# A change to a kernel

A Trainium2 kernel in raw Bass. Each change is traced through the code before it is run; then its result is given, and at the end why.

## The inputs

From the reference program:

~~~python
D_MODEL = 1024
BATCH = 1
SEQ = 512
DEPTH = 2
DEC_BATCH = 8
DEC_SEQ = 16
PAST_LEN = 512
CHUNK = 64
MIX_WIDTH = D_MODEL
RET_HEADS = 4
RET_HEAD_DIM = 64
RET_WIDTH = RET_HEADS * RET_HEAD_DIM
FOX_HEADS = 8
FOX_HEAD_DIM = 64
FOX_WIDTH = FOX_HEADS * FOX_HEAD_DIM
CONV_DIM = MIX_WIDTH - RET_WIDTH - FOX_WIDTH
CONV_W = 3
FFN_CONV_W = 3
D_FF = 256 * ((8 * D_MODEL // 3 + 255) // 256)
FOX_QBLOCK = 128
ROPE_BASE = 10000.0
NORM_EPS = 1e-6
PROJ_SIZES = (RET_WIDTH,) * 4 + (FOX_WIDTH,) * 3 + (FOX_HEADS,) + (CONV_DIM,) * 3
PROJ_DIM = sum(PROJ_SIZES)
kernel_name = "hybrid_streaming_retention_fox_conv"
_drawn_inputs = setup_inputs
def setup_inputs(seed: int = 0) -> dict:
    key = jax.random.key(seed)
    ks = jax.random.split(key, 24)
    f32 = jnp.float32
    nrm = lambda k, shape, sc: jax.random.normal(k, shape, f32) * sc
    return {
        "x_prompt": nrm(ks[0], (BATCH, SEQ, D_MODEL), 1.0),
        "x_sample": nrm(ks[1], (DEC_BATCH, DEC_SEQ, D_MODEL), 1.0),
        "cache_fox_k": nrm(ks[2], (DEPTH, DEC_BATCH, PAST_LEN, FOX_HEADS, FOX_HEAD_DIM), 1.0),
        "cache_fox_v": nrm(ks[3], (DEPTH, DEC_BATCH, PAST_LEN, FOX_HEADS, FOX_HEAD_DIM), 1.0),
        "cache_fox_logf": jax.nn.log_sigmoid(jax.random.uniform(ks[4], (DEPTH, DEC_BATCH, PAST_LEN, FOX_HEADS), f32, 1.0, 6.0)),
        "state_ret": nrm(ks[5], (DEPTH, DEC_BATCH, RET_HEADS, RET_HEAD_DIM, RET_HEAD_DIM), 0.3),
        "state_conv": nrm(ks[6], (DEPTH, DEC_BATCH, CONV_W - 1, CONV_DIM), 1.0),
        "state_ffn_conv": nrm(ks[7], (DEPTH, DEC_BATCH, FFN_CONV_W - 1, D_FF), 1.0),
        "norm_mix": 1.0 + nrm(ks[8], (DEPTH, D_MODEL), 0.02),
        "w_in": nrm(ks[9], (DEPTH, D_MODEL, PROJ_DIM), D_MODEL ** -0.5),
        "ret_gn_gain": 1.0 + nrm(ks[10], (DEPTH, RET_WIDTH), 0.02),
        "fox_q_gain": 1.0 + nrm(ks[11], (DEPTH, FOX_HEADS, FOX_HEAD_DIM), 0.02),
        "fox_k_gain": 1.0 + nrm(ks[12], (DEPTH, FOX_HEADS, FOX_HEAD_DIM), 0.02),
        "fox_f_bias": jax.random.uniform(ks[13], (DEPTH, FOX_HEADS), f32, 1.0, 6.0),
        "conv_w": nrm(ks[14], (DEPTH, CONV_W, CONV_DIM), CONV_W ** -0.5),
        "w_out": nrm(ks[15], (DEPTH, MIX_WIDTH, D_MODEL), MIX_WIDTH ** -0.5),
        "norm_ffn": 1.0 + nrm(ks[16], (DEPTH, D_MODEL), 0.02),
        "w_gate": nrm(ks[17], (DEPTH, D_MODEL, D_FF), D_MODEL ** -0.5),
        "w_up": nrm(ks[18], (DEPTH, D_MODEL, D_FF), D_MODEL ** -0.5),
        "ffn_conv_w": nrm(ks[19], (DEPTH, FFN_CONV_W, D_FF), FFN_CONV_W ** -0.5),
        "w_down": nrm(ks[20], (DEPTH, D_FF, D_MODEL), D_FF ** -0.5),
    }
def setup_inputs(seed=0):
    import zlib
    import numpy as np
    out = dict(_drawn_inputs(seed))
    spreads = {}
    factors = {'ret_gn_gain': 6.532, 'fox_q_gain': 8.0, 'fox_k_gain': 2.873}
    for name, (base, spread) in spreads.items():
        noise = np.random.default_rng([zlib.crc32(name.encode()), seed]).standard_normal(out[name].shape)
        drawn = base * np.exp(spread * noise) if base else spread * noise
        out[name] = __import__('jax').numpy.asarray(drawn.astype(out[name].dtype))
    for name, factor in factors.items():
        out[name] = (out[name] * factor).astype(out[name].dtype)
    return out
~~~

## The kernel

This version passes the check below. Parts that the changes do not touch are left out, as marked.

~~~python
from contextlib import ExitStack
import numpy as np
import concourse.bass as bass
from concourse import mybir
F32 = mybir.dt.float32
F32R = mybir.dt.float32r
BF16 = mybir.dt.bfloat16
ACT = mybir.ActivationFunctionType
ALU = mybir.AluOpType
X = mybir.AxisListType.X
P = 128
D = 1024
KT = D // P
SEQ, NB, NS, PAST = 512, 8, 16, 512
NTOK = SEQ + NB * NS
TT = NTOK // P
TP = SEQ // P
TS = TP
DEPTH = 2
# ... lines 20 to 27 left out
HALF = NTOK // 2
# ... lines 29 to 34 left out
SLOTS = 3
FL, CC, CH, CB, WO, G0 = 4, 22, 24, 26, 28, 36
C0 = 2
SLABS = G0 + 4 + 6 * (PAIRS - 1) + 2
LOOP0 = G0 + 4
DLAST = SLABS - 2
# ... lines 41 to 90 left out
class Banks:
# ... lines 92 to 97 left out
        assert key not in self.jobs
# ... lines 99 to 102 left out
        for _, bank in jobs:
            per[bank] += 1
        self.per = per
        for key, bank in jobs:
# ... lines 107 to 111 left out
        bank, before, per = self.jobs[key]
        v = l * self.n[bank] + (before + 1)
        return v if per is None else v + it * per[bank]
    def bank(self, key):
        return self.jobs[key][0]
    def wait_room(self, eng, key, l, it=None):
        eng.wait_ge(self.free[self.bank(key)], self.count(key, l, it))
    def wait_full_before(self, eng, key, l, it=None):
        eng.wait_ge(self.full[self.bank(key)], self.count(key, l, it) - 1)
    def wait_full(self, eng, key, l, it=None):
        eng.wait_ge(self.full[self.bank(key)], self.count(key, l, it))
    def wait_taken(self, eng, key, l, it=None):
        eng.wait_ge(self.free[self.bank(key)], self.count(key, l, it) + 1)
    def wait_all_taken(self, eng, keys, l):
        last = {self.bank(key): key for key in sorted(keys, key=lambda key: self.jobs[key][1])}
        for key in last.values():
# ... lines 128 to 158 left out
RING = (2, 3, 4, 5, 6, 7, 8, 0, 1)
# ... lines 160 to 238 left out
        for key, b in batch_jobs(n):
# ... lines 240 to 252 left out
    for key, b in end_jobs():
# ... lines 254 to 256 left out
def build(nc, a):
    with ExitStack() as ctx:
        sems = {}
        def sem(name):
            sems[name] = ctx.enter_context(nc.semaphore(name))
            return sems[name]
        bank = [ctx.enter_context(nc.psum_tensor(f"bank{i}", [P, 512], F32)) for i in range(8)]
        B = Banks([sem(f"full{i}") for i in range(8)], [sem(f"free{i}") for i in range(8)])
# ... lines 265 to 293 left out
        whi = own("whi", [P, SLOTS, 1024], F32R)
        wlo = own("wlo", [P, SLOTS, 1024], F32R)
# ... lines 296 to 321 left out
        (fqT, fkT, fv, h11, h12, guhi, gulo, gact, t2h, t2l, s1, s2) = region(
            [("fqT", [P, 4, NTOK], F32), ("fkT", [P, 4, NTOK], F32), ("fv", [P, TT, FW], F32)],
            [("h11", [P, 4, HALF], F32), ("h12", [P, 4, HALF], F32)],
            [("guhi", [P, 2, NTOK], F32R), ("gulo", [P, 2, NTOK], F32R), ("gact", [P, 2, NY], F32),
# ... lines 326 to 353 left out
        (xn, t1h, t1l, tA, n2, n1, ptr, rso, qw, pf, k0, ps, pTs, ob) = region(
# ... lines 355 to 361 left out
            [("ps", [P, 2, 640], F32), ("pTs", [P, 2, 640], F32), ("ob", [P, 2, P], F32)])
# ... lines 363 to 371 left out
        def part(hi, s):
            main, extra = (whi, xhi) if hi else (wlo, xlo)
# ... lines 374 to 392 left out
        y_stored = sem("y_stored")
        pool_const = sem("pool_const")
        sel_ready = sem("sel_ready")
        raw_in = [sem(f"raw_in{i}") for i in range(SLOTS)]
        up1_in = sem("up1_in")
        hi_split = sem("hi_split")
        lo_split = sem("lo_split")
        slab_used = sem("slab_used")
# ... lines 401 to 406 stand in the diff
        lc_in = sem("lc_in")
        dec_in = sem("dec_in")
        s0_in = sem("s0_in")
# ... lines 410 to 415 stand in the diff
        h_hi = sem("h_hi")
        fl_z = sem("fl_z")
        fl_e = sem("fl_e")
        lf_ready = sem("lf_ready")
        lcd_ready = sem("lcd_ready")
        nct_ready = sem("nct_ready")
# ... lines 422 to 469 left out
        def mark(first, n, key):
            for s_ in range(first, first + n - 1):
                used_index[s_] = len(used_index)
            final[first + n - 1] = key
# ... lines 474 to 477 left out
        for first, k in ((CC, "cc_"), (CH, "ch_"), (CB, "cb_")):
            mark(first, 2, (k, 1, 1))
# ... lines 480 to 496 left out
        def slot(n):
            return n % SLOTS
# ... lines 499 to 501 left out
        def wait_loaded(eng, n, l):
            s = slot(n)
            eng.wait_ge(raw_in[s], 16 * (l * LOADS[s] + (n // SLOTS + 1 if n < LOOP0 else LOADS[s])))
        def wait_loaded_loop(eng, j, l, it):
# ... lines 506 to 508 left out
            s = slot(LOOP0 + j)
            eng.wait_ge(raw_in[s], it * (16 * PER_TURN[s]) + 16 * (l * LOADS[s] + UNTIL_LOOP[s] + 1 + j // 3))
        def nth(n, l, more=1):
            return l * EVENTS + (n if n < DLAST else EV_LAST + n - DLAST) + more
# ... lines 513 to 525 left out
        def forget_raw(n):
            return raw[:, slot(n), 0:width(n)].rearrange("p (k n) -> p k n", k=4)
# ... lines 528 to 535 left out
        def _(sp):
# ... lines 537 to 540 left out
            def load(n, l, src, at_event=None):
# ... lines 542 to 546 left out
                dst = raw[:, slot(n), 0:width(n)].rearrange("p (k n) -> p k n", k=src.shape[1])
                sp.dma_start(dst, src).then_inc(raw_in[slot(n)], 16)
# ... lines 549 to 566 left out
            def down_src(l, it, c):
                v = a["w_down"][bass.ds(l, 1), bass.ds(it * 256, 256) if it is not None else
                                slice((PAIRS - 1) * 256, DFF), :]
# ... lines 570 to 590 left out
            for l in range(DEPTH):
# ... lines 592 to 637 left out
                for t in range(TT):
                    sp.wait_ge(fn_ready, l * (2 * TT) + TT + t + 1)
                    if t < TP:
                        dst = a["p_fox_k"][bass.ds(l, 1)].rearrange("o b s h d -> (o b s) (h d)")[t * P:(t + 1) * P, :]
                    else:
                        dst = a["s_fox_k"][bass.ds(l, 1)].rearrange("o b s h d -> (o b s) (h d)")
                    sp.dma_start(dst, n2[:, t % 2, :]).then_inc(k_stored[t % 2], 16)
# ... lines 645 to 697 left out
                for c, e in ((0, 8), (1, 13)):
                    load(DLAST + c, l, down_src(l, None, c), (e, PAIRS - 2))
                if l + 1 < DEPTH:
# ... lines 701 to 710 left out
                for k_, (p_, s_), c0, c1 in ((0, ("p_conv", "s_conv"), 0, CW), (1, ("p_ffn", "s_ffn"), CW, CW + DFF)):
                    sp.dma_start(a[p_][bass.ds(l, 1)].rearrange("o b w c -> (o b w) c"), lrows[0:2, c0:c1]).then_inc(stores, 16)
                    sp.dma_start(a[s_][bass.ds(l, 1)].rearrange("o b w c -> (o b w) c"), lrows[2:18, c0:c1]).then_inc(stores, 16)
                if l + 1 < DEPTH:
                    sp.wait_ge(stores, l * (16 * STORES) + 16 * STORES)
                    wait_k_stored(sp, TT - 2, l)
# ... lines 717 to 736 stand in the diff
            pool.memset(small[:, :], 0.0)
            pool.drain().then_inc(pool_const, 1)
            def rsqrt(ss, var, rs, n, scale, done):
                pool.tensor_scalar(col(var, n), col(ss, n), scale, EPS, ALU.mult, ALU.add)
                pool.drain()
# ... lines 742 to 747 left out
            for l in range(DEPTH):
# ... lines 749 to 799 left out
                def queries(b, u):
                    for par in range(2):
                        dst = qbd[64 * par:64 * par + 64, u, :].rearrange("p (c s) -> p c s", c=4)[:, :, 16 * par:16 * par + 16]
                        src = fqT[64 * par:64 * par + 64, :, SEQ + NS * b:SEQ + NS * b + NS]
                        pool.tensor_copy(dst, src)
# ... lines 805 to 837 left out
                def weight_sums(kind, it, before):
# ... lines 839 to 842 left out
                    for name, out, x_, y_, op in (("S1", s1, quarter(kind, "A21"), quarter(kind, "A22"), ALU.add),
# ... lines 844 to 871 left out
        def _(act):
            split_to = [0]
            def split(n, l):
# ... lines 875 to 878 left out
                act.activation(whi[:, slot(n), 0:width(n)], raw[:, slot(n), 0:width(n)], ACT.Copy).then_inc(hi_split, 1)
            def upto(n, l):
                while split_to[0] <= n:
                    if split_to[0] >= SLOTS or l == 0:
                        wait_used(act, split_to[0] - SLOTS, l)
                    elif split_to[0] == 0:
                        B.wait_full(act, ("u", "loop", "a4"), l - 1, PAIRS - 2)
                    else:
                        B.wait_full(act, ("d", "end", split_to[0] - 1, TT - 1), l - 1)
                    split(split_to[0], l)
                    split_to[0] += 1
# ... lines 890 to 910 left out
            def down_hi(c, l, it):
                wait_loaded_loop(act, 2 + c, l, it)
                act.activation(whi[:, c, :], raw[:, slot(LOOP0 + 2 + c), :], ACT.Copy).then_inc(hi_split, 1)
            def norm(which, l, splits):
# ... lines 915 to 920 left out
                def second_half(t):
                    c0 = max(HALF - t * P, 0)
                    for g, out in enumerate((h12, h22)):
                        B.wait_taken(act, ("hT", which, t, g), l)
                        ins = act.activation(out[:, :, t * P + c0 - HALF:(t + 1) * P - HALF],
                                             bank[B.bank(("hT", which, t, g))][:, :].rearrange("p (k n) -> p k n", k=4)[:, :, c0:],
                                             ACT.Copy)
                    ins.then_inc(h_full, 1)
                for t in range(TT + 1):
                    if l == 0 and which == 0 and t == 1:
                        rounded(0)
                        upto(1, l)
                    if t < TT:
                        act.wait_ge(x_in[t], 16)
                        act.wait_ge(x_done, l * (2 * TT) + (which * TT + TT + t + 1))
                        if t >= 2:
                            B.wait_full(act, ("hT", which, t - 2, 1), l)
# ... lines 938 to 948 stand in the diff
            act.dma_start(vb[0:1, 0, 0:2, :].rearrange("p k n -> p (k n)"), a["norm_mix"][bass.ds(0, 1)]).then_inc(gains_in, 16)
            act.wait_ge(pool_const, 1)
            act.activation(xn[:, 1, 0:1], mhalf[:, 0:1], ACT.Square)
            for l in range(DEPTH):
                split_to[0] = 0
                def evac(key, out, l, it=None, view=None):
# ... lines 955 to 962 left out
                upto(FL + 1, l)
                evac("taps", taps[:, :, :], l, view=lambda b: b[:, 0:NCT * NTAP].rearrange("p (c n) -> p c n", c=NCT))
                upto(C0 + 4, l)
                for half in range(2):
                    evac(("fl", half), flr[:, half * HALF:(half + 1) * HALF], l, view=lambda b: b[0:2 * FH, 0:HALF])
                upto(C0 + 6, l)
# ... lines 969 to 973 left out
                def turned(name, dst, n, l):
                    for t in range(TT):
                        if name == "rt" and t == TT - 1:
                            for t_ in range(2):
                                silu_tile(t_)
                        evac((name, t), dst[:, :, t * P:(t + 1) * P], l, view=quad)
                        if t in (0, 1, 3):
                            upto(n + t - t // 3, l)
# ... lines 982 to 989 left out
                upto(C0 + 10, l)
# ... lines 991 to 993 left out
                upto(C0 + 11, l)
                act.wait_ge(gn_d, l + 1)
                act.activation(gnsq[:, :, :], gnd[:, :, :], ACT.Square).then_inc(gn_sq, 1)
                for c in (2, 3):
                    k_ = C0 + 4 * c + 3
                    upto(k_ + 2, l)
                    for t in range(TT):
# ... lines 1001 to 1005 left out
                        if t == 1:
                            upto(k_ + 3, l)
                    turned(*(("qT", fqT) if c == 2 else ("kT", fkT)), k_ + 4, l)
                k_ = C0 + 19
                for t in range(TT):
                    evac(("c", 4, t), fv[:, t, :], l)
                    if t == 1:
                        upto(k_ + 3, l)
# ... lines 1014 to 1023 left out
                upto(k_ + 4, l)
# ... lines 1025 to 1028 left out
                upto(WO - 1, l)
# ... lines 1030 to 1037 left out
                for n in range(NU + 3):
# ... lines 1039 to 1052 left out
                    if n < NU:
# ... lines 1054 to 1065 left out
                        if n in (2, 4, 8):
                            upto(WO + (2, 4, 8).index(n), l)
# ... lines 1068 to 1073 left out
                def step(n):
# ... lines 1075 to 1079 left out
                    if n < NB:
                        act.wait_ge(smax, l * NB + n + 1)
                        o = SB + 8 * (n % 2)
                        for key, c0, n_, acc in ((("ss", n), 0, 512, 3), (("sn", n), 512, P, 4)):
                            act.activation(ps[:, n % 2, c0:c0 + n_], bank[B.bank(key)][:, 0:n_], ACT.Exp, bias=col(o + 2),
# ... lines 1085 to 1089 left out
                upto(G0 - 1, l)
                norm(1, l, {0: G0, 3: G0 + 1, 4: G0 + 2})
                def gate(*parts):
                    for ft, half in parts:
                        key = ("g", "pro", ft, half)
                        B.wait_full(act, key, l)
                        for c0, c1, t0 in token_pieces(half):
                            src = bank[B.bank(key)][:, c0:c1]
# ... lines 1098 to 1100 left out
                            else:
                                ins = act.activation(gpad[:, ft, 2 + t0:2 + t0 + c1 - c0], src, ACT.Copy)
# ... lines 1103 to 1135 left out
                def copied(kind, name, it):
# ... lines 1137 to 1139 left out
                    for c0, c1, t0 in token_pieces(half):
                        src = bank[B.bank(key)][:, c0:c1]
# ... lines 1142 to 1145 left out
                        else:
                            out = gpad[:, ft, 2 + t0:2 + t0 + c1 - c0] if kind == "g" else gu[:, ft, t0:t0 + c1 - c0]
                            ins = act.activation(out, src, ACT.Copy)
                    ins.then_inc(B.free[B.bank(key)], 1)
                def pair(it, further, first=False):
                    act.wait_ge(glast, it + (l * PAIRS + 1))
                    copied("g", "a1", it)
                    if first:
                        copied("g", "c1", it)
                        copied("g", "a2", it)
                    act.wait_ge(gu_done, it + (l * PAIRS + 1))
                    act.activation(guhi[:, :, :], gu[:, :, :], ACT.Copy).then_inc(gu_hi, 1)
                    if not first:
                        copied("g", "c1", it)
                    B.wait_full(act, ("g", "loop", "c1"), l, it)
                    down_hi(1, l, it)
                    if not first:
# ... lines 1163 to 1175 left out
                    if further:
# ... lines 1177 to 1180 left out
                        copied("u", "c1", it)
# ... lines 1182 to 1187 left out
                    else:
                        copied("u", "a1", it)
                        copied("u", "c1", it)
                        B.wait_full(act, ("u", "loop", "a2"), l, it)
                        split(DLAST, l)
                        copied("u", "a2", it)
                        B.wait_full(act, ("u", "loop", "a3"), l, it)
                        split(DLAST + 1, l)
                pair(0, True, first=True)
# ... lines 1197 to 1200 left out
                act.activation(guhi[:, 0, :], gu[:, 0, :], ACT.Copy).then_inc(gu_hi_end, 1)
                act.wait_ge(gu_done, l * PAIRS + PAIRS)
                act.activation(guhi[:, 1, :], gu[:, 1, :], ACT.Copy).then_inc(gu_hi_end, 1)
# ... lines 1204 to 1208 left out
        def _(dve):
            split_to = [0]
            def split(n, l):
# ... lines 1212 to 1216 left out
                s_, w_ = slot(n), width(n)
                dve.tensor_tensor(wlo[:, s_, 0:w_], raw[:, s_, 0:w_], whi[:, s_, 0:w_].bitcast(F32),
                                  ALU.subtract).then_inc(lo_split, 1)
            def upto(n, l):
                while split_to[0] <= n:
                    split(split_to[0], l)
                    split_to[0] += 1
            def part_lo(kind, i, l, it):
                name = WINO[i][1]
                dve.wait_ge(hi_split, event(wino_event(kind, i), l, it))
                s_ = wino_block(kind, i)
                src = by_k(sums[name][:, :]) if name in sums else quarter(kind, name)
                dve.tensor_tensor(by_k(part(False, s_)), src, by_k(part(True, s_).bitcast(F32)),
                                  ALU.subtract).then_inc(lo_split, 1)
            def down_lo(c, l, it):
                dve.wait_ge(hi_split, event(7 + c, l, it))
                dve.tensor_tensor(wlo[:, c, :], raw[:, slot(LOOP0 + 2 + c), :], whi[:, c, :].bitcast(F32),
# ... lines 1234 to 1236 left out
            def norm(which, l, splits, before=lambda t: None):
# ... lines 1238 to 1244 left out
                for t in range(TT + 1):
                    if which == 0 or t != TP - 1:
                        before(t)
                    if l == 0 and which == 0 and t == 1:
                        remainder(0)
                        upto(1, l)
# ... lines 1251 to 1269 left out
                    if t in splits:
                        upto(splits[t], l)
            def heads(ap, n=FH):
                return ap.rearrange("p (h d) -> p h d", h=n)
            def add_last(t, l):
                for c in range(2):
                    key = ("d", "end", c, t)
                    B.wait_full(dve, key, l)
# ... lines 1278 to 1283 stand in the diff
                for r0 in (64, 96):
                    dve.drain()
                    dve.tensor_tensor(small[:, 536:544], small[:, 536:544], ident[:, r0:r0 + 8], ALU.add)
                dve.drain()
                dve.tensor_copy(sel[:, :, :], small[:, 536:544].unsqueeze(2).to_broadcast([P, FH, P])).then_inc(sel_ready, 1)
            dve.wait_ge(gains_spread, 1)
# ... lines 1290 to 1292 left out
            dve.wait_ge(pool_const, 1)
            for l in range(DEPTH):
                split_to[0] = 0
                def complete_last(t):
                    for t_ in (0, 1) if t == 0 else range(t + 1, min(t + 2, TT)):
                        add_last(t_, l - 1)
# ... lines 1299 to 1302 left out
                upto(C0 + 5, l)
# ... lines 1304 to 1307 left out
                for t in range(TT):
# ... lines 1309 to 1329 left out
                    dve.tensor_tensor(nv[:, :, 1, :], tav[:, :, 1, :], tb[:, :, 1, :], ALU.add).then_inc(rot_ready, 1)
                    if t in (0, 3):
                        upto(C0 + 6 + t // 3, l)
                upto(C0 + 9, l)
# ... lines 1334 to 1337 left out
                dve.tensor_tensor(lf[:, :, :], bank[B.bank("flT")][:, 0:40].rearrange("p (t h) -> p t h", t=TT),
                                  fbias[:, :].unsqueeze(1).to_broadcast([P, TT, FH]), ALU.add).then_inc(B.free[B.bank("flT")], 1)
# ... lines 1340 to 1363 left out
                dve.tensor_tensor(st[:, 1, :], st[:, 0, :], chunk_of[1], ALU.add)
                dve.drain()
                dve.tensor_tensor(st[:, 2, :], st[:, 1, :], chunk_of[2], ALU.add)
                dve.drain()
                dve.tensor_tensor(pst[:, :, :].rearrange("p c n -> p (c n)"), st[:, 2, :], chunk_of[3],
                                  ALU.add).then_inc(B.free[B.bank("rst")], 1)
# ... lines 1370 to 1372 left out
                upto(C0 + 10, l)
# ... lines 1374 to 1385 left out
                for hp in range(2):
                    key = f"rds{hp}"
                    dve.scalar_tensor_tensor(out=s0[:, hp, :], in0=s0[:, hp, :], scalar=K("g16")[:, hp:hp + 1],
                                             in1=bank[B.bank(key)][:, :], op0=ALU.mult,
                                             op1=ALU.add).then_inc(B.free[B.bank(key)], 1)
# ... lines 1391 to 1393 left out
                for hp in range(2):
                    key = ("ro", hp)
                    B.wait_full(dve, key, l)
                    dve.tensor_reduce(by_pair(col(GS, 16), hp),
                                      bank[B.bank(key)][:, :].rearrange("p (t r d) -> p t r d", t=TP, r=2), X, ALU.add)
                B.wait_full(dve, "rsoT", l)
                dve.tensor_reduce(col(GS + 16, 4), bank[B.bank("rsoT")][:, 0:4 * HD].rearrange("p (g d) -> p g d", g=4), X, ALU.add)
# ... lines 1401 to 1413 left out
                upto(C0 + 11, l)
                dve.wait_ge(gn_sq, l + 1)
                dve.tensor_reduce(col(GV, 20), gnsq[:, :, :], X, ALU.add).then_inc(gn_v, 1)
                upto(C0 + 12, l)
# ... lines 1418 to 1423 left out
                for c in (2, 3):
                    i = c - 2
                    k_ = C0 + 4 * c + 3
                    upto(k_ + 2, l)
                    gain = fqg if c == 2 else fkg
                    for t in range(TT + 1):
                        if t < TT:
                            dve.wait_ge(fsq, l * (2 * TT) + i * TT + t + 1)
                            dve.tensor_reduce(col(FSS[i] + 8 * t, 8), heads(tA[:, t % 2, :]), X, ALU.add).then_inc(fss, 1)
                        if t > 0:
                            s_ = t - 1
                            key = ("c", c, s_)
                            dve.drain()
                            dve.wait_ge(frs, l * (2 * TT) + i * TT + s_ + 1)
# ... lines 1438 to 1441 left out
                            if s_ >= 2:
                                B.wait_full(dve, ("qT" if c == 2 else "kT", s_ - 2), l)
                                if c == 3:
                                    wait_k_stored(dve, s_ - 2, l)
# ... lines 1446 to 1450 left out
                            dve.tensor_tensor(n2[:, s_ % 2, :], n1[:, :], gain[:, :], ALU.mult).then_inc(fn_ready, 1)
# ... lines 1452 to 1455 left out
                    if c == 2:
# ... lines 1457 to 1462 left out
                        dve.tensor_scalar(u_, e, 1.0, None, ALU.add).then_inc(fl_z, 1)
# ... lines 1464 to 1657 left out
                def add(key, c, t, it=None):
                    B.wait_full(dve, key, l, it)
                    dve.tensor_tensor(x[:, t, 512 * c:512 * c + 512], x[:, t, 512 * c:512 * c + 512],
                                      bank[B.bank(key)][:, :], ALU.add).then_inc(B.free[B.bank(key)], 1)
# ... lines 1662 to 1667 left out
                def complete(t):
                    for t_ in (0, 1) if t == 0 else range(t + 1, min(t + 2, TT)):
                        add(("wo", 1, t_), 1, t_)
                        dve.drain().then_inc(x_done, 1)
# ... lines 1672 to 1695 left out
                upto(G0 + 3, l)
# ... lines 1697 to 1720 left out
                def added(kind, name, it):
# ... lines 1722 to 1725 left out
                    for c0, c1, t0 in token_pieces(half):
                        src = bank[B.bank(key)][:, c0:c1]
                        t1 = None if t0 is None else t0 + c1 - c0
                        out = out_of(ft, t0, t1)
                        ins = dve.tensor_tensor(out, out, by_batch(src) if t0 is None else src, ALU.add)
                    ins.then_inc(B.free[B.bank(key)], 1)
                def first_sums(l):
                    def down_add(n):
                        add(("d", "loop", n // TT, n % TT), n // TT, n % TT, 0)
                    B.wait_taken(dve, ("g", "loop", "a1"), l, 0)
                    added("g", "b1", 0)
                    B.wait_taken(dve, ("g", "loop", "c1"), l, 0)
                    added("g", "a3", 0)
                    dve.wait_ge(gu_hi, l * (PAIRS - 1) + 1)
                    lo(gulo[:, :, :], gu[:, :, :], guhi[:, :, :]).then_inc(gu_ready, 1)
# ... lines 1741 to 1758 left out
                def turn_sums(it):
                    def down_add(n):
                        add(("d", "loop", n // TT, n % TT), n // TT, n % TT, it)
                    dve.wait_ge(gu_hi, it + (l * (PAIRS - 1) + 1))
                    lo(gulo[:, :, :], gu[:, :, :], guhi[:, :, :]).then_inc(gu_ready, 1)
# ... lines 1764 to 1768 left out
                    B.wait_taken(dve, ("g", "loop", "c1"), l, it)
# ... lines 1770 to 1783 left out
                def pair(it, further, first=False):
                    def down_add(n):
                        add(("d", "loop", n // TT, n % TT), n // TT, n % TT, it)
                    if first:
# ... lines 1788 to 1803 left out
                    if not further:
                        split(DLAST, l)
                    gate_lo(3)
                    B.wait_taken(dve, ("u", "loop", "c1"), l, it)
# ... lines 1808 to 1829 left out
                pair(0, True, first=True)
                with dve.Fori(1, PAIRS - 2) as it:
                    pair(it, True)
                pair(PAIRS - 2, False)
                for ft in range(2):
                    dve.wait_ge(gu_hi_end, l * 2 + ft + 1)
                    ins = lo(gulo[:, ft, :], gu[:, ft, :], guhi[:, ft, :])
# ... lines 1837 to 1844 stand in the diff
            identb = maskb[:, 0:P]
            def mm(out, lhsT, rhs, start, stop):
                return pe.matmul(out, lhsT=lhsT, rhs=rhs, start=start, stop=stop, skip_group_check=True)
            def mm3(out, lh, ll, rh, rl, start, stop):
                mm(out, lh, rh, start, False)
                mm(out, lh, rl, False, False)
                return mm(out, ll, rh, False, stop)
            def fill(ins, key):
                ins.then_inc(B.full[B.bank(key)], 1)
            def ready(n, l):
                pe.wait_ge(lo_split, nth(n, l, SLOTS + 1))
# ... lines 1856 to 1858 left out
            def tm_slab(n, i, last_, acts, nk, kbase, keys, l, tiles=range(TT)):
                ready(n, l)
                s_ = slot(n)
                hi, lo_ = acts
                for t in tiles:
                    out = bank[B.bank(keys[t])][:, :]
                    if i == 0:
                        B.wait_room(pe, keys[t], l)
                    for k in range(nk):
                        ts = slice(t * P, t * P + P)
                        ins = mm3(out, hi[:, kbase + k, ts], lo_[:, kbase + k, ts], whi[:, s_, 512 * k:512 * k + 512],
                                  wlo[:, s_, 512 * k:512 * k + 512], i == 0 and k == 0, last_ and k == nk - 1)
                    if last_:
                        fill(ins, keys[t])
                if not last_ and t == TT - 1:
                    ins.then_inc(slab_used, 1)
            def fm_job(n0, keys, l, parts=(0, 1)):
                for i in parts:
                    ready(n0 + i, l)
                    s_ = slot(n0 + i)
                    for key in keys:
# ... lines 1880 to 1883 left out
                        for k in range(4):
                            ws = slice(256 * k + P * ft, 256 * k + P * ft + P)
                            ts = slice(half * HALF, half * HALF + HALF)
                            ins = mm3(out, whi[:, s_, ws], wlo[:, s_, ws], hhi[:, 4 * i + k, ts], hlo[:, 4 * i + k, ts],
                                      i == 0 and k == 0, i == 1 and k == 3)
                        if i == 1:
                            fill(ins, key)
                    if i == 0 and keys[-1][-2:] == (1, 1):
                        ins.then_inc(slab_used, 1)
            def transposes(key, parts, l, it=None):
# ... lines 1894 to 1896 left out
                for dst, src in parts:
                    ins = pe.transpose(dst, src, ident[0:src.shape[0], 0:src.shape[0]])
                fill(ins, key)
# ... lines 1900 to 1913 left out
                                         for k in range(4)], l)
                    after(t)
            def turn(name, src, t, l):
                key = (name, t)
                bk = bank[B.bank(key)]
                transposes(key, [(bk[:, k * P:k * P + P], src[:, k * P:k * P + P]) for k in range(4)], l)
# ... lines 1920 to 1925 stand in the diff
                for i, t0, t1, t in CHUNK_PARTS:
                    tm_slab(C0 + 4 * c + i, i, i == 3, (hhi, hlo), 2, 2 * i, [("c", c, t_) for t_ in range(TT)], l,
                            tiles=range(t0, t1))
# ... lines 1929 to 1938 stand in the diff
                    if l > 0 and t < 2:
                        down_end(3 + t, l - 1)
                    if l == 0 and t == 0:
                        B.wait_taken(pe, ("hT", 0, 0, 0), l)
                        for i in range(2):
                            chunk0(i, l, [0])
# ... lines 1945 to 1947 left out
                    elif l > 0 and t == 2:
                        for t_ in range(2):
                            wait_h(0, l, t_)
# ... lines 1951 to 1964 left out
                for i in range(2):
                    ready(FL + i, l)
                for half in range(2):
                    key = ("fl", half)
                    B.wait_room(pe, key, l)
                    ts = slice(half * HALF, half * HALF + HALF)
                    for k in range(KT):
                        for h_ in (hhi, hlo):
                            ins = mm(bank[B.bank(key)][0:2 * FH, 0:HALF], wfl[:, k, :, :].rearrange("p s n -> p (s n)"),
                                     h_[:, k, ts], k == 0 and h_ is hhi, k == KT - 1 and h_ is hlo)
                        if half == 1 and k == 3:
                            ins.then_inc(slab_used, 1)
                    fill(ins, key)
# ... lines 1978 to 1981 left out
                def chunk2(i, tiles, l):
                    tm_slab(C0 + 8 + i, i, i == 3, (hhi, hlo), 2, 2 * i, [("c", 2, t) for t in range(TT)], l, tiles=tiles)
# ... lines 1984 to 1991 left out
                fill(ins, "flT")
                B.wait_all_taken(pe, [("rt", t) for t in range(TT)] + [("c", 1, t) for t in range(TT)], l)
                def scores(hp):
                    for par in range(2):
                        B.wait_room(pe, ("rs", hp, par), l)
                    for c in range(TP):
                        ts = slice(c * P, (c + 1) * P)
                        for par in range(2):
                            r0 = 64 * par
                            key = ("rs", hp, par)
                            ins = mm(bank[B.bank(key)][:, ts], rT[r0:r0 + 64, 2 + hp, ts], rT[r0:r0 + 64, hp, ts], True, True)
                            if c == TP - 1:
                                fill(ins, key)
                def retained(hp):
# ... lines 2006 to 2009 left out
                    for c in range(TP):
                        ts = slice(c * P, (c + 1) * P)
                        for par in range(2):
                            h = 2 * hp + par
                            ins = mm(bank[B.bank(key)][64 * par:64 * par + 64, ts], rv[:, c, h * HD:(h + 1) * HD],
                                     ptr[:, hp, par, ts], True, c == 0)
                        for par in range(2) if c > 0 else ():
                            r0 = 64 * par
                            ins = mm(bank[B.bank(key)][r0:r0 + 64, ts], st[r0:r0 + 64, c - 1, hp * HD:(hp + 1) * HD],
                                     decq[r0:r0 + 64, hp, (c - 1) * P:c * P], False, True)
                    fill(ins, key)
# ... lines 2021 to 2023 left out
                for t in range(TP):
                    for hp in range(2):
                        for par in range(2):
                            c = slice((2 * hp + par) * HD, (2 * hp + par + 1) * HD)
                            o = (2 * t + hp) * HD
                            ins = mm(bank[B.bank("rst")][64 * par:64 * par + 64, o:o + HD], kw[:, t, c], rv[:, t, c], True, True)
                fill(ins, "rst")
# ... lines 2031 to 2046 left out
                for hp in range(2):
                    for par in range(2):
# ... lines 2049 to 2052 left out
                        if hp == 1:
                            fill(ins, key)
                for h in range(RH):
# ... lines 2056 to 2065 left out
                    else:
                        fill(ins, key)
# ... lines 2068 to 2078 left out
                for hp in range(2):
                    for b in range(NB):
                        c0 = hp * P + b * NS
                        for par in range(2):
                            r0 = 64 * par
                            ins = mm(out[r0:r0 + 64, c0:c0 + NS], s0[r0:r0 + 64, hp, b * HD:(b + 1) * HD],
                                     qw[r0:r0 + 64, hp, b * NS:(b + 1) * NS], False, b == NB - 1)
                fill(ins, "rso")
# ... lines 2087 to 2153 left out
                for n in range(NU + 3):
                    if n < NU:
# ... lines 2156 to 2167 left out
                        for par in range(2):
                            for qb, o, N in fox_offsets(qbs):
                                ins = mm(out[par][:, o + N - P:o + N], identb, maskb[:, P:2 * P], False, True)
                            fill(ins, ("fs", n, par))
# ... lines 2172 to 2193 left out
                    if n >= 3:
# ... lines 2195 to 2208 left out
                        if m % 3 == 2:
                            fill(ins, key)
                    if n in (2, 3):
                        gated(1, n - 2)
                def turned(n):
# ... lines 2214 to 2226 left out
                    if n >= 2:
                        B.wait_taken(pe, ("so", n - 2), l)
                        parts.append((bk[:, P:2 * P], ob[:, n % 2, :]))
                    transposes(key, parts, l)
                def values(n):
# ... lines 2232 to 2237 left out
                    for k in range(5):
                        for p_ in range(4):
                            c = slice(p_ * P, (p_ + 1) * P)
# ... lines 2241 to 2243 left out
                    fill(ins, key)
# ... lines 2245 to 2248 left out
                def out_slab(n, l, tiles=range(TT)):
                    c, i = divmod(n, 4)
                    tm_slab(WO + n, i, i == 3, (hhi, hlo), 2, 2 * i, [("wo", c, t) for t in range(TT)], l, tiles=tiles)
# ... lines 2252 to 2272 left out
                def first_half(t):
                    if t < 2:
                        out_end(3 + t)
                    if t == TP - 1:
                        for t_ in range(TP - 1):
                            wait_h(1, l, t_)
# ... lines 2279 to 2287 left out
                def products(kind, it):
                    for i, (name, _, tokens) in enumerate(WINO):
# ... lines 2290 to 2295 left out
                        s_ = wino_block(kind, i)
                        hi, lo_ = t_hi_lo[tokens]
                        for k in range(4):
                            ws = slice(P * k, P * k + P)
                            ins = mm3(out, part(True, s_)[:, ws], part(False, s_)[:, ws], hi[:, k, :], lo_[:, k, :],
                                      k == 0 and name[1] == "1", k == 3)
                        fill(ins, key)
                def down(it):
                    pe.wait_ge(gu_ready, it + (l * PAIRS + 1))
                    for c in range(2):
                        wait_lo(pe, 7 + c, l, it)
                        for t in range(TT):
                            key = ("d", "loop", c, t)
                            B.wait_room(pe, key, l, it)
                            ts = slice(t * P, t * P + P)
                            for k in range(2):
                                s_ = (RING[7 + k] if c == 0 else RING[k])
                                ins = mm3(bank[B.bank(key)][:, :], guhi[:, k, ts], gulo[:, k, ts], part(True, s_),
                                          part(False, s_), k == 0, k == 1)
                            fill(ins, key)
                with pe.Fori(0, PAIRS - 1) as it:
                    products("g", it)
                    down(it)
                    products("u", it)
                pe.wait_ge(glast, l * PAIRS + PAIRS)
                for g in range(6):
# ... lines 2322 to 2329 stand in the diff
OUTS = (("y_prompt", (1, SEQ, D)), ("y_sample", (NB, NS, D)),
        ("p_fox_k", (DEPTH, 1, SEQ, FH, HD)), ("p_fox_v", (DEPTH, 1, SEQ, FH, HD)), ("p_fox_logf", (DEPTH, 1, SEQ, FH)),
        ("p_ret", (DEPTH, 1, RH, HD, HD)), ("p_conv", (DEPTH, 1, 2, CW)), ("p_ffn", (DEPTH, 1, 2, DFF)),
        ("s_fox_k", (DEPTH, NB, NS, FH, HD)), ("s_fox_v", (DEPTH, NB, NS, FH, HD)), ("s_fox_logf", (DEPTH, NB, NS, FH)),
        ("s_ret", (DEPTH, NB, RH, HD, HD)), ("s_conv", (DEPTH, NB, 2, CW)), ("s_ffn", (DEPTH, NB, 2, DFF)))
def kernel(**inputs):
# ... lines 2336 to 2341 left out
    arrays.update(c_tables=c_tables, c_decay=c_decay, c_masks=c_masks.astype(ml_dtypes.bfloat16))
# ... lines 2343 to 2350 left out
~~~

## The check

Each version is built for the chip and then run in the instruction-level simulator with its race detector on. The run must end, and the outputs must be finite and agree with the reference within bounds. A version can fail by a data race, a semaphore race, a deadlock, NaN or inf, wrong values, a read of memory that it has not written, or a refusal by the build. The simulator fills memory that was never written with NaN and refuses most reads of bytes that still belong to an earlier tile.

## Change 1, to the kernel above

~~~diff
--- before.py
+++ after.py
@@ -401,6 +401,7 @@
         rows_in = sem("rows_in")
         gains_in = sem("gains_in")
         gains_spread = sem("gains_spread")
+        ones_ready = sem("ones_ready")
         gains_second = sem("gains_second")
         xn_half = sem("xn_half")
         foxg_in = sem("foxg_in")
@@ -410,6 +411,8 @@
         k_in = [sem(f"k_in{i}") for i in range(2)]
         v_in = [sem(f"v_in{i}") for i in range(2)]
         x_done = sem("x_done")
+        x_piece = sem("x_piece")
+        half_full = sem("half_full")
         sumsq = sem("sumsq")
         rstd = sem("rstd")
         xn_ready = sem("xn_ready")
@@ -717,20 +720,28 @@
                     wait_k_stored(sp, TT - 1, l)
                     apart(sp)
             for t in range(TT):
+                if t == TT - 1:
+                    dst = a["y_sample"].rearrange("b s d -> (b s) d")
+                    for i, c0, c1 in ((0, 0, 512), (1, 512, 768)):
+                        sp.wait_ge(x_piece, i + 1)
+                        sp.dma_start(dst[:, c0:c1], x[:, t, c0:c1]).then_inc(y_stored, 16)
                 sp.wait_ge(x_done, 2 * TT * DEPTH + TT + t + 1)
                 dst = a["y_prompt"][0, t * P:(t + 1) * P, :] if t < TP else a["y_sample"].rearrange("b s d -> (b s) d")
-                sp.dma_start(dst, x[:, t, :]).then_inc(y_stored, 16)
+                if t < TT - 1:
+                    sp.dma_start(dst, x[:, t, :]).then_inc(y_stored, 16)
+                else:
+                    sp.dma_start(dst[:, 768:], x[:, t, 768:]).then_inc(y_stored, 16)
             sp.wait_ge(stores, DEPTH * 16 * STORES)
             wait_k_stored(sp, TT - 2, DEPTH - 1)
             wait_k_stored(sp, TT - 1, DEPTH - 1)
-            sp.wait_ge(y_stored, 16 * TT)
+            sp.wait_ge(y_stored, 16 * (TT + 2))
         @block.gpsimd
         def _(pool):
             for b in range(8):
                 pool.sem_inc(B.free[b], 1)
             pool.sem_inc(lo_split, SLOTS)
             pool.sem_inc(x_done, 2 * TT)
-            pool.memset(ob[0:1, 0, :], 1.0)
+            pool.memset(ob[0:1, 0, :], 1.0).then_inc(ones_ready, 1)
             pool.memset(mhalf[:, :], -0.5)
             pool.memset(lfx[:, :, :], 0.0)
             pool.memset(ncp[:, :].bitcast(F32), 0.0)
@@ -938,11 +949,11 @@
                         act.activation(xn[:, t % 2, :], x[:, t, :], ACT.Square, accum_out=col(SS + t)).then_inc(sumsq, 1)
                     if t > 1 or t == 1 and (l > 0 or which > 0):
                         rounded(t - 1)
-                    if t in splits:
-                        upto(splits[t], l)
                     if l == 0 and which == 0 and t == 0:
                         act.wait_ge(gains_spread, 2)
                         act.activation(gains[:, 512:], bank[7][:, :], ACT.Copy).then_inc(gains_second, 1)
+                    if t in splits:
+                        upto(splits[t], l)
                     if which == 1 and t >= TT - 1:
                         for t_ in (2, 3) if t < TT else (4,):
                             second_half(t_)
@@ -1278,6 +1289,15 @@
                     dve.tensor_tensor(x[:, t, 512 * c:512 * c + 512], x[:, t, 512 * c:512 * c + 512],
                                       bank[B.bank(key)][:, :], ALU.add).then_inc(B.free[B.bank(key)], 1)
                 dve.drain().then_inc(x_done, 1)
+            def add_final(t, l):
+                keys = [("d", "end", c, t) for c in range(2)]
+                second = bank[B.bank(keys[1])]
+                B.wait_full(dve, keys[0], l)
+                dve.tensor_tensor(x[:, t, 0:512], x[:, t, 0:512], bank[B.bank(keys[0])][:, :], ALU.add).then_inc(x_piece, 1)
+                dve.wait_ge(half_full, 1)
+                dve.tensor_tensor(x[:, t, 512:768], x[:, t, 512:768], second[:, 0:256], ALU.add).then_inc(x_piece, 1)
+                B.wait_full(dve, keys[1], l)
+                dve.tensor_tensor(x[:, t, 768:], x[:, t, 768:], second[:, 256:512], ALU.add).then_inc(x_done, 1)
             def selector():
                 ident = K("ident")
                 dve.tensor_tensor(small[:, 536:544], ident[:, 0:8], ident[:, 32:40], ALU.add)
@@ -1837,8 +1857,9 @@
                 ins.then_inc(gu_ready, 1)
                 split(DLAST + 1, l)
                 if l + 1 == DEPTH:
-                    for t in range(TT):
+                    for t in range(TT - 1):
                         add_last(t, l)
+                    add_final(TT - 1, l)
         @block.tensor
         def _(pe):
             ident = K("ident")
@@ -1920,6 +1941,21 @@
             def down_end(t, l):
                 for c in range(2):
                     tm_slab(DLAST + c, 0, True, (guhi, gulo), 2, 0, [("d", "end", c, t_) for t_ in range(TT)], l, tiles=[t])
+            def down_final(t, l):
+                tm_slab(DLAST, 0, True, (guhi, gulo), 2, 0, [("d", "end", 0, t_) for t_ in range(TT)], l, tiles=[t])
+                key = ("d", "end", 1, t)
+                ready(DLAST + 1, l)
+                s_ = slot(DLAST + 1)
+                B.wait_room(pe, key, l)
+                ts = slice(t * P, t * P + P)
+                for h in range(2):
+                    for k in range(2):
+                        c0 = 512 * k + 256 * h
+                        ins = mm3(bank[B.bank(key)][:, 256 * h:256 * h + 256], guhi[:, k, ts], gulo[:, k, ts],
+                                  whi[:, s_, c0:c0 + 256], wlo[:, s_, c0:c0 + 256], k == 0, k == 1)
+                    if h == 0:
+                        ins.then_inc(half_full, 1)
+                fill(ins, key)
             def chunk0(i, l, tiles=range(TT)):
                 tm_slab(i, i, i == 3, (hhi, hlo), 2, 2 * i, [("c", 0, t) for t in range(TT)], l, tiles=tiles)
             def chunk(c, l, name, ready_):
@@ -1929,10 +1965,11 @@
                     if t is not None:
                         ready_(t)
                         turn(name, n2[:, t % 2, :], t, l)
-            pe.wait_ge(pool_const, 1)
+            pe.wait_ge(ones_ready, 1)
             pe.wait_ge(gains_in, 16)
             for c in range(2):
                 mm(bank[6 + c][:, :], ob[0:1, 0, :], vb[0:1, 0, c, :], True, True).then_inc(gains_spread, 1)
+            pe.wait_ge(pool_const, 1)
             pe.wait_ge(ident_in, 16)
             for l in range(DEPTH):
                 def first_slabs(t):
@@ -2322,8 +2359,10 @@
                     bk = bank[B.bank(("last", g))]
                     transposes(("last", g), [(bk[0:NLAST, k * P:(k + 1) * P], last[:, 4 * g + k, :]) for k in range(4)], l)
                 pe.wait_ge(gu_ready, l * PAIRS + PAIRS)
-                for t in range(TT if l + 1 == DEPTH else 3):
+                for t in range(TT - 1 if l + 1 == DEPTH else 3):
                     down_end(t, l)
+                if l + 1 == DEPTH:
+                    down_final(TT - 1, l)
 INS = ("x_prompt", "x_sample", "cache_fox_k", "cache_fox_v", "cache_fox_logf", "state_ret", "state_conv",
        "state_ffn_conv", "norm_mix", "w_in", "ret_gn_gain", "fox_q_gain", "fox_k_gain", "fox_f_bias", "conv_w",
        "w_out", "norm_ffn", "w_gate", "w_up", "ffn_conv_w", "w_down")
~~~

### Trace

1. Hunks in order.
- New semaphores `ones_ready`, `x_piece`, `half_full`.
- SP tail: the last tile's store (t = TT-1 = 4) is split into columns 0:512, 512:768 and 768:1024. The total wait on `y_stored` becomes 16 * (TT + 2).
- Pool: the memset of `ob[0:1, 0, :]` now increments `ones_ready`.
- ACT `norm`: the copy of `bank[7]` into `gains[:, 512:]` moves ahead of `upto(splits[t], l)`.
- DVE: new `add_final`, three adds into `x[:, 4, :]`. It replaces `add_last` for tile 4 of the last layer.
- PE: new `down_final`, which fills the bank of ("d", "end", 1, 4) in two column halves. The PE prologue waits `ones_ready` first and `pool_const` after the two gain matmuls. The tail calls `down_final(TT - 1, l)`.

2. Do the store counts add up? TT = 5, so tiles 0 to 3 give 4 DMAs and tile 4 gives 3, in all 7. The final wait is 16 * 7 = 112, and only these DMAs are shown incrementing `y_stored`. Its one use is the full sum, so completions in any order are harmless. The count agrees.

3. Does SP wait for each piece of x? `sp.wait_ge(x_piece, i + 1)` needs 1 for columns 0:512 and 2 for 512:768. The first add increments `x_piece` to 1 on completion and the second to 2, both on the in-order DVE queue. The third piece waits `x_done` at 2*5*2 + 5 + 5 = 30. Pool gives 10 to start. Each layer gives 5 in its second norm and its end adds give 5, 10 for a layer. For layer 0 those end adds are the ones that `complete_last` makes during the next norm, so they are that norm's five. That gives 10 + 5 (layer 0, second norm) + 5 + 5 (layer 1, first and second norm) + 5 (end) = 30, with the last from `x[:, t, 768:]`. The old code raised it on a drain and the new one raises it on the add itself, whose increment comes at its completion. The stores read columns that no later add writes, so no write meets a read still in flight.

4. Is the Pool and PE prologue sound? The operand `ob[0:1, 0, :]` is written by the memset that carries `ones_ready`, and `vb` by the DMA behind `gains_in` >= 16. PE waits on both before `mm(bank[6 + c][:, :], ...)`. PE then waits `pool_const`, so everything after the gain matmuls keeps its old order. `ob` shares a region with `xn` and others, whose full layout is in left-out lines. The write to `xn[:, 1, 0:1]` by ACT stands behind `pool_const`, unchanged, and PE reads `ob` no later than before. With ps and pTs ahead of it (5,120 bytes each per partition), `ob` begins at 10,240 bytes if that group is packed from the region's start, past the 8 KiB that two 1024-column fp32 rows would take. Nothing printed turns this into a new hazard.

5. Can the ACT reorder deadlock? At t = 0 of layer 0 ACT waits `gains_spread` >= 2 before any further `upto`. The PE matmuls behind that wait need `ones_ready` and `gains_in`. The first comes from Pool near its start, and the second from a DMA that ACT itself issued earlier in its queue. Neither needs the splits that now come later, so there is no cycle through the printed lines. The splits depend on raw loads and slot use, which the copy of bank 7 does not touch.

6. Does `down_final` build legal matmuls? For each half h and k, the moving operand is `whi[:, s_, c0:c0 + 256]` with c0 = 512k + 256h, so 0, 512, 256, 768. Every slice stays inside 1024, and the output is 256 columns of one bank. These are the same weights that `tm_slab` takes as `512 * k:512 * k + 512`, cut in two. k = 0 starts and k = 1 stops. `ready(DLAST + 1, l)` and `wait_room` stand ahead.

7. Does the second `start` damage the first half? At h = 1, k = 0 the flag clears the written-bits of the whole bank. The PSUM page of the Trainium skill says that bits are cleared and data is not. The first half is already complete and gets no further accumulation, so its values stand.

8. What of the missing `B.free` increments in `add_final`? These are the last two jobs of the last layer. PE issues nothing after `down_final`, so no printed `wait_room` follows them. The bank assignment of the two keys is in left-out lines. `tm_slab` at i = 0 waits for room for key 0, and `wait_room` for key 1 needs the earlier user of its own bank. That is an earlier job whose `add_last` frees it, unless both keys share one bank, which the unseen table would have to say. No stall is shown.

9. Who orders the read of `second[:, 0:256]` against PE? After the six matmuls of h = 0, PE runs `ins.then_inc(half_full, 1)` and goes straight on to h = 1. There six matmuls write `bank[B.bank(key)][:, 256:512]`. DVE runs `dve.wait_ge(half_full, 1)` and then reads `second[:, 0:256]`. That wait orders the read after half 0 only. PE takes no wait between the halves, and `fill(ins, key)` comes after the last matmul. So DVE's read and PE's h = 1 writes have no order between them.

10. Are disjoint columns enough? The bytes differ: columns 0:256 are read and 256:512 written. But the 512 fp32 columns are one 2 KiB bank, and both accesses cover all 128 partitions, hence the same four quadrants. The Trainium skill's PSUM page says that a TensorE write and a VectorE read in one bank and quadrant collide even at disjoint columns, raise PSUM_COLLISION, and give wrong data to the reader. Its rule guards by bank and quadrant, not by address.

11. Do they meet in time? DVE begins the 512-column add for key 0 at `fill` of key 0. By the VectorE table that is about (120 + 512) / 0.96, or 658 ns. Meanwhile PE does h = 0: six 256-column matmuls at 107 ns or more, about 640 ns, and then as long again for h = 1. The read of about 390 ns thus falls inside the h = 1 writes on the natural schedule. If DVE comes late the overlap may shrink, but no semaphore excludes it.

12. Does the old code share this? `add_last` waits `B.wait_full(dve, key, l)` before it reads a bank, after the last matmul of the key. The new early read is the one access that leaves this rule.

13. Weighing. Stores, counts, prologue, flags and slices close. The open fault is the bank shared by PE's second half and DVE's early add in `add_final`, present in the last tile of the last layer with nothing to order it. The forecast is a PSUM bank conflict reported as a race. What could spare it is a detector that compares bytes only, in which case the values would come out right.

Verdict before the run: it fails with a data race (chance of passing: 22 in 100).

### Result

The version failed with a data race.

~~~text
PsumBankConflict: PSUM bank conflict (core 0): DVE READ(bank7) and the earlier PE WRITE(bank7) both use PSUM bank 7, partitions 0-31, and nothing orders them: the earlier instruction is PE instruction #9420 and engine DVE is only synchronized with PE instructions through #9414.
Prior Instruction I-12618 :  PE Matmult out=[dt.float32@bank7_set+256:[[512, 128], [1, 256]]] in=[dt.float32r@whi_53_set+2816:[[3072, 128], [1, 256]], dt.float32r@gulo_89_set+1152:[[1280, 128], [1, 128]]] start_tensor_calc=False stop_tensor_calc=True tile_size=(128, 128) tile_position=(0, 0)  update:S[full7]++1
Current Instruction I-5851 : DVE TensorTensor wait:S[half_full]>=1 out=[dt.float32@x_55_set+4608:[[5120, 128], [1, 256]]] in=[dt.float32@x_55_set+4608:[[5120, 128], [1, 256]], dt.float32@bank7_set:[[512, 128], [1, 256]]] op=AluOpType.add  update:S[x_piece]++1
~~~

## Trying a fix

Steps 9 and 10 found this fault. PE #9420 is the last `h == 1` matmul, which writes bank 7 from column 256 and raises `full7`. DVE's read of columns 0:256 follows only `half_full`, which covers PE through #9414. The halves need separate banks, the second one already emptied.

~~~diff
--- before.py
+++ after.py
@@ -512,4 +512,8 @@
             s = slot(LOOP0 + j)
             eng.wait_ge(raw_in[s], it * (16 * PER_TURN[s]) + 16 * (l * LOADS[s] + UNTIL_LOOP[s] + 1 + j // 3))
+        def spare_end():
+            busy = [B.bank(("d", "end", c, TT - 1)) for c in range(2)]
+            ends = [("d", "end", c, t) for t in range(TT - 1) for c in range(2)]
+            return [key for key in ends if B.bank(key) not in busy][-1]
         def nth(n, l, more=1):
             return l * EVENTS + (n if n < DLAST else EV_LAST + n - DLAST) + more
@@ -1298,5 +1302,5 @@
                 dve.tensor_tensor(x[:, t, 512:768], x[:, t, 512:768], second[:, 0:256], ALU.add).then_inc(x_piece, 1)
                 B.wait_full(dve, keys[1], l)
-                dve.tensor_tensor(x[:, t, 768:], x[:, t, 768:], second[:, 256:512], ALU.add).then_inc(x_done, 1)
+                dve.tensor_tensor(x[:, t, 768:], x[:, t, 768:], bank[B.bank(spare_end())][:, 256:512], ALU.add).then_inc(x_done, 1)
             def selector():
                 ident = K("ident")
@@ -1950,7 +1954,10 @@
                 ts = slice(t * P, t * P + P)
                 for h in range(2):
+                    out = bank[B.bank(key if h == 0 else spare_end())]
+                    if h == 1:
+                        B.wait_taken(pe, spare_end(), l)
                     for k in range(2):
                         c0 = 512 * k + 256 * h
-                        ins = mm3(bank[B.bank(key)][:, 256 * h:256 * h + 256], guhi[:, k, ts], gulo[:, k, ts],
+                        ins = mm3(out[:, 256 * h:256 * h + 256], guhi[:, k, ts], gulo[:, k, ts],
                                   whi[:, s_, c0:c0 + 256], wlo[:, s_, c0:c0 + 256], k == 0, k == 1)
                     if h == 0:
~~~

The second half goes to the bank of the last end job outside tile 4's two banks, after `wait_taken` shows that DVE's `add_last` has emptied it. DVE reads it after `full7`, raised by PE's last matmul. No count changes, and that add precedes `add_final`, so no cycle arises. The risk is the left-out bank table: some earlier end job must lie outside those banks. A further fault in the rewritten tail could also have been hidden. Chance of passing: 86 in 100.

The patched version passed the check.

The pass confirms that with the halves in separate banks the early read no longer conflicts with the second half's writes, which still have no order against it and need none. It does not prove the other hunks singly, and the patched version was not run on a chip. The patch cures the fault and keeps all three stores and the early add. It gives up one freedom: PE waits between the halves until the borrowed bank's `add_last` is done, which its reuse needs. Which bank `spare_end()` returns rests on the left-out table. No other printed place needs mending.

## Why change 1 failed

The rule that decides is the one that step 10 takes from the PSUM page of the Trainium skill: the unit of conflict is the bank and quadrant, not the column. Before the change, each end read stood behind `B.wait_full`, raised by the job's last matmul, so PE had finished with that bank. A chip would likely be harmed whenever the two accesses overlap: the page measured collisions with wrong data for the reader.

The trace in hindsight. Steps 9 and 10 decided it, and both hold. The sums of steps 2 and 3 recount to 112 and 30, and the times of step 11 to about 658, 640 and 390 ns.

The result settles step 13's doubt about a detector that compares bytes only: this one goes by bank and partitions. Steps 4 (region layout) and 8 (bank assignment) rested on left-out lines. The pass of the patched version, which keeps the store, prologue and reorder hunks, shows no fault from them together.

To carry over. When a job in one PSUM bank is split so that another engine reads the first part early, check that the producer's later writes go to a different bank or quadrant or wait for the read; disjoint columns are not enough.
